# A change to a kernel

A Trainium2 kernel in Tile for eight cores. Each change is traced through the code before it is run; then its result is given, and at the end why.

## The inputs

From the reference program:

~~~python
D_MODEL = 2048
BATCH = 1
SEQ = 256
DEPTH = 2
N_MEM = 256
GRID_W = 64
HEAD_DIM = 128
MIX_WIDTH = D_MODEL
MEM_HEADS = 4
MEM_WIDTH = MEM_HEADS * HEAD_DIM
TOK_WIDTH = MIX_WIDTH - MEM_WIDTH
CHUNK = 128
A_GROUPS = TOK_WIDTH // HEAD_DIM
A_GROUP_DIM = HEAD_DIM
Q_HEADS = TOK_WIDTH // HEAD_DIM
KV_HEADS = 4
Q_PER_KV = Q_HEADS // KV_HEADS
KV_WIDTH = KV_HEADS * HEAD_DIM
Q_BLOCK = 128
ROPE_THETA = 10000.0
ROPE_PAIRS = HEAD_DIM // 4
D_FF = ((8 * D_MODEL // 3 + 255) // 256) * 256
N_MIXERS = 2
N_A = (DEPTH + 1) // 2
N_B = DEPTH // 2
EPS = 1e-6
kernel_name = "hybrid_gmlp_axial_gqa_memory_encoder"
_drawn_inputs = setup_float32
def setup_float32(seed: int = 0) -> dict:
    key = jax.random.key(0)
    ks = jax.random.split(key, 20)
    f32 = jnp.float32
    def nrm(k, shape, fan_in):
        return jax.random.normal(k, shape, f32) * (fan_in ** -0.5)
    def gain(k, shape):
        return 1.0 + 0.02 * jax.random.normal(k, shape, f32)
    return {
        "x": jax.random.normal(ks[0], (BATCH, SEQ, D_MODEL), f32),
        "mem": jax.random.normal(ks[1], (BATCH, N_MEM, D_MODEL), f32),
        "g_mix": gain(ks[2], (DEPTH, D_MODEL)),
        "g_ffn": gain(ks[3], (DEPTH, D_MODEL)),
        "w_in_a": nrm(ks[4], (N_A, D_MODEL, 2 * TOK_WIDTH + MEM_WIDTH), D_MODEL),
        "g_v_a": gain(ks[5], (N_A, TOK_WIDTH)),
        "w_spatial": nrm(ks[6], (N_A, A_GROUPS, CHUNK, CHUNK), CHUNK),
        "b_spatial": 0.02 * jax.random.normal(ks[7], (N_A, A_GROUPS, CHUNK), f32),
        "w_in_b": nrm(ks[8], (N_B, D_MODEL, TOK_WIDTH + 2 * KV_WIDTH + MEM_WIDTH), D_MODEL),
        "g_q_b": gain(ks[9], (N_B, HEAD_DIM)),
        "g_k_b": gain(ks[10], (N_B, HEAD_DIM)),
        "g_mem": gain(ks[11], (DEPTH, D_MODEL)),
        "w_mem_kv": nrm(ks[12], (DEPTH, D_MODEL, 2 * MEM_WIDTH), D_MODEL),
        "g_mq": gain(ks[13], (DEPTH, HEAD_DIM)),
        "g_mk": gain(ks[14], (DEPTH, HEAD_DIM)),
        "w_out": nrm(ks[15], (DEPTH, MIX_WIDTH, D_MODEL), MIX_WIDTH),
        "w_gate_up": nrm(ks[16], (DEPTH, D_MODEL, 2 * D_FF), D_MODEL),
        "w_down": nrm(ks[17], (DEPTH, D_FF, D_MODEL), D_FF),
    }
def setup_float32(seed=0):
    import zlib
    import numpy as np
    out = dict(_drawn_inputs(seed))
    spreads = {}
    factors = {'g_mix': 3.162,
     'g_ffn': 3.025,
     'g_v_a': 4.681,
     'b_spatial': 4.845,
     'g_q_b': 8.0,
     'g_k_b': 8.0,
     'g_mem': 8.0,
     'g_mq': 8.0,
     'g_mk': 8.0}
    for name, (base, spread) in spreads.items():
        noise = np.random.default_rng([zlib.crc32(name.encode()), seed]).standard_normal(out[name].shape)
        drawn = base * np.exp(spread * noise) if base else spread * noise
        out[name] = __import__('jax').numpy.asarray(drawn.astype(out[name].dtype))
    for name, factor in factors.items():
        out[name] = (out[name] * factor).astype(out[name].dtype)
    return out
def setup_inputs():
    return {k: jnp.asarray(v).astype(jnp.bfloat16) for k, v in setup_float32(0).items()}
~~~

## The kernel

This version passes the check below. Parts that the changes do not touch are left out, as marked.

~~~python
import numpy as np
import concourse.bass as bass
from concourse import mybir
from concourse.masks import make_identity
AX = ("core_a", "core_b", "hbm")
GROUPS = [list(range(8))]
BF = mybir.dt.bfloat16
F32 = mybir.dt.float32
H = mybir.dt.float16
AF = mybir.ActivationFunctionType
ALU = mybir.AluOpType
EPS = 1e-6
PACE_US = 2.4
DEP = mybir.DependencyInfo(mybir.DependencyClass.Sync, mybir.DependencyReason.DATA)
D = 2048
FF = 5632
FL = FF // 8
CH = ((0, 384), (384, 320))
FT = ((0, 128), (128, 128), (256, 128), (384, 112), (496, 112), (608, 96))
def input_shard_spec():
    return {
        "x": (None, None, AX),
        "mem": (None, None, AX),
        "g_mix": (None, AX),
        "g_ffn": (None, AX),
        "w_out": (None, None, AX),
        "w_down": (None, None, AX),
        "w_mem_kv": (None, AX, None),
        "g_mem": (None, AX),
    }
def rope_tables():
    t = np.arange(256)
    freqs = 10000.0 ** (-np.arange(32, dtype=np.float32) / 32)
    ar = (t // 64).astype(np.float32)[:, None] * freqs
    ac = (t % 64).astype(np.float32)[:, None] * freqs
    ang = np.concatenate([ar, ar, ac, ac], axis=-1)
    cos, sin = np.cos(ang), np.sin(ang).reshape(256, 2, 2, 32).copy()
    sin[:, :, 0] *= -1.0
    tab = np.stack([cos.reshape(256, 128), sin.reshape(256, 128)], axis=1)
    return tab.astype(np.float32)
def kernel(tc, ins, outs):
    nc = tc.nc
    out = outs[0]
    ve, se, te, gp = nc.vector, nc.scalar, nc.tensor, nc.gpsimd
# ... lines 45 to 50 left out
    vp64 = nc.vector.snap(vpar * 64)
# ... lines 52 to 61 left out
    ):
        def mm(name="mm"):
            return mmp.tile([128, 512], F32, name=name, tag="mm")
        def tr(cols=512, dt=H):
            return trp.tile([128, cols], dt, name="tr", tag="tr")
        paced = []
        held = []
        def hold(ins):
            held.append(ins)
        def wload(out, in_, us=None):
            d = nc.sync.dma_start(out=out, in_=in_)
            if us is None:
                us = 2.0 / 333e3
                for v in out.shape:
                    us *= v
                if 2 * out.shape[-1] < 512:
                    us *= 2
            start = paced[-1][1] if paced else 0.0
            for (_, e, prev) in reversed(paced):
                if e <= start - PACE_US:
                    tc.add_manual_dep(d.ins, prev.ins.name, DEP, reason="pace")
                    break
            while held:
                tc.add_manual_dep(d.ins, held.pop().ins.name, DEP, reason="hold")
            paced.append((start, start + us, d))
            return d
        x_own = ap.tile([128, 2, 256], BF, name="x_own", tag="red", bufs=2)
        nc.sync.dma_start(out=x_own[:], in_=ins["x"][0].rearrange("(h p) c -> p h c", p=128))
        rows_a = cp.tile([4, 128], BF, name="rows_a")
        nc.scalar.dma_start(out=rows_a[:], in_=ins["g_mix"].rearrange("l (k p) -> (l k) p", p=128))
        m_own = ap.tile([128, 2, 256], BF, name="m_own", tag="red", bufs=2)
        nc.sync.dma_start(out=m_own[:], in_=ins["mem"][0].rearrange("(h p) c -> p h c", p=128))
        act_warm = cp.tile([128, 1], F32, name="act_warm")
        ve.memset(act_warm[:], 0.0)
        def warm(func):
            se.activation(out=act_warm[:], in_=act_warm[:], func=func)
        warm(AF.Gelu)
        rows_f = cp.tile([4, 128], BF, name="rows_f")
        nc.scalar.dma_start(out=rows_f[:], in_=ins["g_ffn"].rearrange("l (k p) -> (l k) p", p=128))
        rows_m = cp.tile([4, 128], BF, name="rows_m")
        nc.scalar.dma_start(out=rows_m[:], in_=ins["g_mem"].rearrange("l (k p) -> (l k) p", p=128))
        rows_q = cp.tile([4, 128], BF, name="rows_q")
        nc.scalar.dma_start(out=rows_q[0:2, :], in_=ins["g_mq"][:, :])
        nc.scalar.dma_start(out=rows_q[2:4, :], in_=ins["g_mk"][:, :])
        def kview(w):
            return w.rearrange("(k p) c -> p k c", p=128)
        wa = kview(ins["w_in_a"][0])
        w_in_a = wp.tile([128, 16, 640], BF, name="w_in_a", tag="w_in", bufs=1)
        def load_in_a(k0, k1):
            for (o, n, off) in ((0, 256, pid * 192), (256, 256, pid * 192 + 1536), (512, 128, j * 128 + 3072)):
                d = wload(w_in_a[:, k0:k1, o:o + n], wa[:, k0:k1, bass.ds(off, n)])
            return d
        def load_in_b():
            wb = kview(ins["w_in_b"][0])
            t = wp.tile([128, 16, 640], BF, name="w_in_b", tag="w_in", bufs=1)
            kv = ((384, 128, j * 128 + 1536), (512, 128, j * 128 + 2048))
            qs = ((0, 256, j * 384 + par * 128), (256, 128, j * 128 + 2560))
            for part, k0 in [(part, k0) for part in (kv, qs) for k0 in range(0, 16, 4)]:
                for (o, n, off) in part:
                    wload(t[:, k0:k0 + 4, o:o + n], wb[:, k0:k0 + 4, bass.ds(off, n)])
            return t
        def load_kv(l):
            t = wp.tile([128, 2, 1024], BF, name=f"w_kv{l}", tag="w_kv", bufs=1)
            for i in range(2):
                wload(t[:, i, :], ins["w_mem_kv"][l][128 * i:128 * i + 128, :])
            return t
        w_kv = [load_kv(0), None]
        def load_wout(l):
            t = wp.tile([128, 16, 256], BF, name=f"w_out{l}", tag="w_out", bufs=1)
            v = t[:].rearrange("p (r s) c -> p r s c", s=2)
            w = ins["w_out"][l]
            if l == 0:
                tok = w[0:1536, :].rearrange("(r s) c -> s r c", s=192)
                for r in (0, 4):
                    wload(v[:, r:r + 4, 0, :], tok[0:128, r:r + 4])
                wload(v[0:64, :, 1, :], tok[128:192])
            else:
                tok = w[0:1536, :].rearrange("(m s) c -> s m c", s=384)
                vm = t[:].rearrange("p (m e s) c -> p m e s c", e=2, s=2)
                for e in range(2):
                    wload(vm[:, :, e, 0, :], tok[256 * e:256 * e + 128])
                for e in range(2):
                    wload(vm[0:64, :, e, 1, :], tok[128 + 64 * e:192 + 64 * e])
            wload(v[64:128, :, 1, :], w[1536:2048, :].rearrange("(r p) c -> p r c", p=64))
            return t
        def load_gu(l, ci, gi, kh, ks=(0, 4)):
            src = kview(ins["w_gate_up"][l])
            o, n = CH[ci]
            t = gu[l].get((ci, kh, gi)) or wp.tile([128, 8, 384], BF, name=f"gu{l}_{ci}{gi}{kh}", tag="gu", bufs=7)
            for k in ks:
                wload(t[:, k:k + 4, 0:n], src[:, 8 * kh + k:8 * kh + k + 4, bass.ds(pid * FL + (gi * FF + o), n)])
            gu[l][ci, kh, gi] = t
        GU = [(ci, gi, kh) for ci in range(2) for gi in range(2) for kh in range(2)]
        def load_wd(l):
            src = ins["w_down"][l].rearrange("(r f) c -> f r c", f=FL)
            ts = []
            for i, (o, n) in enumerate(FT):
                t = wp.tile([128, 8, 256], BF, name=f"wd{l}_{i}", tag="wd", bufs=6)
                for r in (0, 4):
                    wload(t[0:n, r:r + 4, :], src[o:o + n, r:r + 4, :])
                ts.append(t)
            return ts
        ident = cp.tile([128, 128], BF, name="ident")
        make_identity(nc, ident[:])
        ident_h = cp.tile([128, 128], H, name="ident_h")
        ve.tensor_copy(out=ident_h[:], in_=ident[:])
        ident_f = cp.tile([128, 128], F32, name="ident_f")
        ve.tensor_copy(out=ident_f[:], in_=ident[:])
        ones = cp.tile([128, 1], BF, name="ones")
        ve.memset(ones[:], 1.0)
        neghalf = cp.tile([128, 8], F32, name="neghalf")
        ve.memset(neghalf[:], -0.5)
        ones8 = cp.tile([128, 8], F32, name="ones8")
        ve.memset(ones8[:], 1.0)
        eps_t = cp.tile([128, 1], F32, name="eps_t")
        ve.memset(eps_t[:], EPS)
        wk = cp.tile([128, 512], BF, name="wk")
        gp.memset(wk[:], 0.5)
        def keep(n):
            p = mm()
            for _ in range(n):
                te.matmul(p[:], lhsT=ident[:], rhs=wk[:], start=True, stop=True)
        def power(o, s, w):
            gp.tensor_tensor(out=o, in0=s, in1=neghalf[:, 0:w], op=ALU.pow)
        def sum8(o, in_, n):
            jk = ap.tile([128, 8], F32, name="jk8", bufs=2)
            ve.tensor_tensor_reduce(out=jk[:], in0=in_, in1=ones8[:], scale=1.0 / n, scalar=EPS, op0=ALU.mult, op1=ALU.add,
                                    accum_out=o)
        evx = [[ap.tile([128, 8, 129], F32, name=f"evx{b}{h}") for h in range(2)] for b in range(2)]
        evm = [ap.tile([128, 8, 97], F32, name=f"evm{h}") for h in range(2)]
        eva = [[ap.tile([FT[3 * ci][1], 8, 384], H, name=f"eva{h}{ci}") for ci in range(2)] for h in range(2)]
        evmix = [e[0][:].rearrange("p r f -> p (r f)")[:, 0:2048].rearrange("p (r f) -> p r f", r=8) for e in eva]
        aT = [[ap.tile([FT[3 * ci][1], 384], H, name=f"aT{h}{ci}") for ci in range(2)] for h in range(2)]
        for h in range(2):
            gp.memset(aT[h][1][96:112, 256:384], 0.0)
        evrv = [ap.tile([128, 8, 1], F32, name=f"evrv{h}") for h in range(2)]
        xT = ap.tile([128, 2, 256], F32, name="xT")
        shared = [t[:] for t in (*evx[0], *evx[1], *evm, *evrv, *eva[0], *eva[1])]
        with tc.collective(replica_groups=GROUPS, shared_outs=shared, sems=29) as cc:
            nsem = [0]
            def bcast(dst, src, kind="repeat"):
                sem = cc.sems[nsem[0]]
                nsem[0] += 1
                pat = "R p f -> S p R f" if kind == "repeat" else "R p S f -> S p R f"
                inc = cc.remote_dma_broadcast_einops(dst[:], src[:], remote_sem=sem, **{kind: pat})
                cc.wait_inc(sem, inc, acquire=[dst[:]])
            def stats(ev, name, col=128):
                r = ap.tile([128, 1], F32, name=name, bufs=2)
                sum8(r[:], ev[:, :, col], D)
                power(r[:], r[:], 1)
                r2 = ap.tile([128, 1], F32, name=name + "s", bufs=2)
                ve.tensor_scalar(out=r2[:], in0=r[:], scalar1=128.0 ** -0.5, scalar2=None, op0=ALU.mult)
                return r, r2
            def xtile(ev, kt):
                R, i = divmod(kt, 2)
                return ev[:, R, 64 * i:64 * i + 64].bitcast(H)
            def payload():
                t = ap.tile([128, 129], F32, name="pay", bufs=4)
                return t, t[:].bitcast(H)
            def own_stats(own, h, pay_t):
                junk = ap.tile([128, 256], BF, name="junk", bufs=2)
                se.activation(out=junk[:], in_=own[:, h, :], func=AF.Square, accum_out=pay_t[:, 128:129])
            load_in_a(0, 2)
            gT = cp.tile([128, 8], F32, name="gT")
# ... lines 226 to 249 left out
            gM = cp.tile([128, 4], F32, name="gM")
# ... lines 251 to 253 left out
            mgT = ap.tile([128, 2, 2, 256], H, name="mgT")
# ... lines 255 to 257 left out
            mss = ap.tile([128, 2], F32, name="mss")
            for h in range(2):
                junk = ap.tile([128, 256], BF, name="junk", bufs=2)
# ... lines 261 to 263 left out
            def mem_kv(l, h, between=None):
                pk = ap.tile([128, 8, 97], F32, name="pk", tag="pd", bufs=2)
                pq = pk[:].bitcast(H).rearrange("p (j q) c -> p j q c", q=2)
                ps = [mm(), mm()]
                for n in range(2):
                    for i in range(2):
                        te.matmul(ps[n][:], lhsT=mgT[:, l, i, 128 * h:128 * h + 128], rhs=w_kv[l][:, i, 512 * n:512 * n + 512],
                                  start=(i == 0), stop=(i == 1))
                if between:
                    between()
                ve.tensor_copy(out=pk[:, :, 96], in_=mss[:, h:h + 1].to_broadcast([128, 8]))
                k4 = ps[0][:].rearrange("p (j c) -> p j c", j=4)
                ve.tensor_copy(out=pq[:, :, 0, 0:128], in_=k4)
                se.activation(out=pq[:, :, 1, 0:128], in_=k4, func=AF.Copy)
                v4 = ps[1][:].rearrange("p (j q c) -> p j q c", j=4, q=2)
                if h == 0:
                    ve.tensor_copy(out=pq[:, :, :, 128:192], in_=v4)
                else:
                    se.activation(out=pq[:, :, :, 128:192], in_=v4, func=AF.Copy)
                return pk
            def mem_send(h, pk):
                bcast(evm[h], pk, "rearrange")
# ... lines 286 to 290 left out
            gcomb = cp.tile([128, 2], F32, name="gcomb")
# ... lines 292 to 294 left out
            gqk_m = cp.tile([128, 4], F32, name="gqk_m")
# ... lines 296 to 301 left out
            wsp = cp.tile([128, 2, 128], BF, name="wsp")
            nc.sync.dma_start(out=wsp[:], in_=ins["w_spatial"][0].rearrange("g t s -> t g s")[:, bass.ds(g0, 2), :])
            brow = cp.tile([2, 128], BF, name="brow")
            nc.sync.dma_start(out=brow[:], in_=ins["b_spatial"][0][bass.ds(g0, 2), :])
            gv = cp.tile([128, 192], BF, name="gv")
            nc.sync.dma_start(out=gv[:], in_=ins["g_v_a"][0][bass.ds(pid * 192, 192)].partition_broadcast(128))
            ind_d = nc.inline_tensor(np.repeat(np.eye(2, dtype=np.float32), 128, axis=1), name="ind2")
            ind_f = cp.tile([2, 192], F32, name="ind_f")
# ... lines 310 to 315 left out
            rt = ap.tile([128, 2, 2, 128], F32, name="rt", tag="yt")
            gqk = cp.tile([128, 2, 128], BF, name="gqk")
            rtab = cp.tile([128, 2, 2, 3, 128], F32, name="rtab")
# ... lines 319 to 324 left out
            def send_x(h, jt, state, gcol, ev, src):
                if jt == 0:
                    state["pay"] = payload()
                    state["sq"] = ap.tile([128, 2, 128], BF, name="sq", bufs=2)
                pay_t, pay = state["pay"]
                xs = xT[:, jt, 128 * h:128 * h + 128]
                ve.tensor_tensor(out=xs, in0=xs, in1=src, op=ALU.add)
                se.activation(out=state["sq"][:, jt, :], in_=xs, func=AF.Square)
                last = ve.tensor_scalar(out=pay[:, 128 * jt:128 * jt + 128], in0=xs,
                                        scalar1=gT[:, gcol + jt:gcol + jt + 1], scalar2=None, op0=ALU.mult)
                def fin():
                    p = tr(2, F32)
                    for i in range(2):
                        te.matmul(p[:, 0:1], lhsT=state["sq"][:, i, :], rhs=ones[:], start=(i == 0), stop=(i == 1))
                    c = se.activation(out=pay_t[:, 128:129], in_=p[:, 0:1], func=AF.Copy)
                    bcast(ev, pay_t)
                    return c
                return last, fin
            rmem = []
            def mem_take(l):
                if not rmem:
                    rmem.extend(stats(evm[h], f"rmem{h}", 96) for h in range(2))
                p = mm()
                for h in range(2):
                    for R in range(8):
                        te.matmul(p[:, 256 * h:256 * h + 192], lhsT=ident_h[:], rhs=evm[h][:, R, 0:96].bitcast(H),
                                  start=(R == 0), stop=(R == 7))
                ss = ap.tile([128, 2], F32, name="kms", bufs=1)
                vm = ap.tile([128, 2, 64], H, name="vm", bufs=2)
                junk = ap.tile([128, 256], BF, name="junk", bufs=2)
                for h in range(2):
                    se.activation(out=junk[:, 0:128], in_=p[:, 256 * h:256 * h + 128], func=AF.Square, scale=rmem[h][1][:],
                                  accum_out=ss[:, h:h + 1])
                se.activation(out=ss[:], in_=ss[:], func=AF.Identity, bias=eps_t[:])
                power(ss[:], ss[:], 2)
                for h in range(2):
                    se.activation(out=vm[:, h, :], in_=p[:, 256 * h + 128:256 * h + 192], func=AF.Copy, scale=rmem[h][0][:])
                return p, ss, vm
            def mem_keys(l, p, ss):
                kh = ap.tile([128, 2, 128], H, name="kmh", bufs=1)
                for h in range(2):
                    ve.tensor_scalar(out=kh[:, h, :], in0=p[:, 256 * h:256 * h + 128], scalar1=rmem[h][0][:],
                                     scalar2=ss[:, h:h + 1], op0=ALU.mult, op1=ALU.mult)
                return kh
            def mem_keys_t(l, kh):
                kmT = ap.tile([128, 2, 128], H, name="kmT", bufs=2)
                t = tr()
                for h in range(2):
                    te.transpose(t[:, 128 * h:128 * h + 128], kh[:, h, :], ident_h[:])
                ve.tensor_scalar(out=kmT[:].rearrange("p a b -> p (a b)"), in0=t[:, 0:256], scalar1=gcomb[:, l:l + 1],
                                 scalar2=None, op0=ALU.mult)
                return kmT
            def probs(parts, scs, n):
                sm = ap.tile([128, n], F32, name=f"sm{n}", bufs=2)
                nb = ap.tile([128, n], F32, name=f"nb{n}", bufs=2)
                prs = []
                i = 0
                for s, k in parts:
# ... lines 383 to 386 left out
                    for q in range(k):
                        pr = ap.tile([128, 256], H, name="pr", bufs=6)
# ... lines 389 to 393 left out
            def norm_diag(sm, i):
                dg = ap.tile([128, 128], H, name="dg", bufs=4)
                ve.tensor_scalar(out=dg[:], in0=ident_h[:], scalar1=sm[:, i:i + 1], scalar2=None, op0=ALU.mult)
                return dg
            def out_proj(l, h, gcol, other=None):
                state = {}
                for jt in range(2):
                    p = mm()
                    for kt in range(16):
                        R, i = divmod(kt, 2)
                        if other and (jt, kt) == (0, 8):
                            other()
                        te.matmul(p[:, 0:128], lhsT=w_out[l][:, kt, 128 * jt:128 * jt + 128],
                                  rhs=evmix[h][:, R, 128 * i:128 * i + 128], start=(kt == 0), stop=(kt == 15))
                    last = send_x(h, jt, state, gcol, evx[1][h], p[:, 0:128])
                return last
            def gate_up(l, ci, h, ev, r, between=None):
# ... lines 411 to 418 left out
                s = ap.tile([128, 384], H, name="s", bufs=2)
                a = ap.tile([128, 384], H, name="a", bufs=2)
                se.activation(out=s[:, 0:n], in_=ps[0][:, 0:n], func=AF.Silu, scale=r[0][:])
                ve.scalar_tensor_tensor(out=a[:, 0:n], in0=ps[1][:, 0:n], scalar=r[0][:], in1=s[:, 0:n], op0=ALU.mult, op1=ALU.mult)
                def send():
                    p = tr()
                    for i in range(3):
                        o, w = FT[3 * ci + i]
                        te.transpose(p[0:w, 128 * i:128 * i + 128], a[:, o - CH[ci][0]:o - CH[ci][0] + w], ident_h[:])
                    if ci == 0:
                        ve.tensor_copy(out=aT[h][0][:], in_=p[:, 0:384])
                    else:
                        ve.tensor_copy(out=aT[h][1][0:112, 0:256], in_=p[0:112, 0:256])
                        se.activation(out=aT[h][1][0:96, 256:384], in_=p[0:96, 256:384], func=AF.Copy)
                    bcast(eva[h][ci], aT[h][ci])
                return send
            def ftiles(ci):
                for i in range(3):
                    for R in range(8):
                        yield i, R, FT[3 * ci + i][1]
            def down_x(l, h, jt, ci, p, other=None):
                for n, (i, R, kk) in enumerate(ftiles(ci)):
                    if other and n == 10:
                        other()
                    te.matmul(p[:, 0:128], lhsT=wd[l][3 * ci + i][0:kk, R, 128 * jt:128 * jt + 128],
                              rhs=eva[h][ci][0:kk, R, 128 * i:128 * i + 128], start=(ci == 0 and n == 0), stop=(ci == 1 and n == 23))
            def down_tok(l, h, c0, c1, ci, p, other=None):
                for n, (i, R, kk) in enumerate(ftiles(ci)):
                    if other and n == 11:
                        other()
                    te.matmul(p[:, 0:c1 - c0], lhsT=eva[h][ci][0:kk, R, 128 * i:128 * i + 128],
                              rhs=wd[l][3 * ci + i][0:kk, R, c0:c1], start=(ci == 0 and n == 0), stop=(ci == 1 and n == 23))
            def ffn_up(l, ev, r, mid):
                pend = None
                for ci in range(2):
                    for h in range(2):
                        pend = gate_up(l, ci, h, ev[h], r[h], pend)
                        if (ci, h) == (0, 1):
                            mid()
                return pend
            zp, zq = [mm(), mm()], [mm(), mm()]
            def z0(k0, k1):
                for kt in range(k0, k1):
                    for h in range(2):
                        te.matmul(zp[h][:, 0:384].rearrange("p (a b) -> p a b", a=2), lhsT=xtile(evx[0][h], kt),
                                  rhs=w_in_a[:, kt, 0:512].rearrange("p (a b) -> p a b", a=2)[:, :, 0:192],
                                  start=(kt == 0), stop=(kt == 15))
                        te.matmul(zq[h][:, 0:128], lhsT=xtile(evx[0][h], kt), rhs=w_in_a[:, kt, 512:640],
                                  start=(kt == 0), stop=(kt == 15))
# ... lines 468 to 474 left out
            wspT = cp.tile([128, 3, 128], BF, name="wspT")
# ... lines 476 to 481 left out
            ind = cp.tile([2, 192], BF, name="ind")
# ... lines 483 to 486 left out
            qb = ap.tile([128, 2, 128], H, name="qb")
            ssq = ap.tile([128, 2], F32, name="ssq")
            for h in range(2):
                v = ap.tile([128, 192], H, name="vb", bufs=2)
                se.activation(out=v[:], in_=zp[h][:, 192:384], func=AF.Gelu, scale=rx[h][0][:])
                sv = ap.tile([128, 1], F32, name="sv", bufs=2)
                junk = ap.tile([128, 256], BF, name="junk", bufs=2)
# ... lines 494 to 496 left out
            for h in range(2):
                u = ap.tile([128, 192], H, name="ub", bufs=2)
# ... lines 499 to 506 left out
            qT0 = ap.tile([128, 2, 128], H, name="qT0")
            ve.tensor_copy(out=qT0[:].rearrange("p a b -> p (a b)"), in_=t[:, 0:256])
            junk = ap.tile([128, 128], BF, name="junkv", bufs=1)
# ... lines 510 to 520 left out
            for h in range(2):
                t = ap.tile([128, 192], F32, name="vg", bufs=2)
# ... lines 523 to 525 left out
            for h in range(2):
# ... lines 527 to 529 left out
                u = ap.tile([128, 256], H, name="uT", bufs=2)
# ... lines 531 to 533 left out
            mp = [ap.tile([128, 256], H, name="mp", bufs=2) for h in range(2)]
            rvs = []
            for h in range(2):
                rv = ap.tile([128, 1], F32, name="rv", bufs=2)
# ... lines 538 to 549 left out
            for h in range(2):
                vn = ap.tile([128, 192], H, name="vn", bufs=2)
                ve.tensor_scalar(out=vn[:], in0=vg[h][:], scalar1=rvs[h][:], scalar2=None, op0=ALU.mult)
                vns.append(vn)
            pT = ap.tile([128, 4, 128], H, name="pT2", tag="pT3", bufs=2)
            se.activation(out=pT[:].rearrange("p a b -> p (a b)"), in_=pTp[:], func=AF.Copy)
            for h in range(2):
# ... lines 557 to 567 left out
                last = se.activation(out=mp[h][64:128, 128:256], in_=pm[64:128, 0:128], func=AF.Copy)
                bcast(evmix[h], mp[h])
            hold(last)
            load_gu(0, *GU[2])
            load_gu(0, *GU[3], ks=(0,))
            warm(AF.Silu)
            pk1 = [mem_kv(1, 0)]
            last, fin = out_proj(0, 0, 4)
            hold(last)
            load_gu(0, *GU[3], ks=(4,))
            last, fin = out_proj(0, 1, 4, fin)
            hold(last)
            for g in GU[4:]:
                load_gu(0, *g)
            wd = [load_wd(0), None]
            w_in_b = load_in_b()
            pk1.append(mem_kv(1, 1, fin))
            r1 = [stats(evx[1][h], f"rx{h}") for h in range(2)]
            for h in range(2):
                mem_send(h, pk1[h])
            def mid0():
                for i in range(3):
                    g = gqk[:, i // 2, :]
                    for h in range(2):
                        ve.tensor_tensor(out=rtab[:, h, 0, i, :], in0=rt[:, h, 0, :], in1=g, op=ALU.mult)
                        s4 = rtab[:, h, 1, i, :].rearrange("p (b s f) -> p b s f", b=2, s=2)
                        r4 = rt[:, h, 1, :].rearrange("p (b s f) -> p b s f", b=2, s=2)
                        g4 = g.rearrange("p (b s f) -> p b s f", b=2, s=2)
                        for s_ in range(2):
                            ve.tensor_tensor(out=s4[:, :, s_, :], in0=r4[:, :, s_, :], in1=g4[:, :, 1 - s_, :], op=ALU.mult)
            send = ffn_up(0, evx[1], r1, mid0)
            pa = [mm(), mm()]
            down_x(0, 0, 0, 0, pa[0])
            send()
            warm(AF.Exp)
            st = {}
            down_x(0, 0, 1, 0, pa[1])
            down_x(0, 0, 0, 1, pa[0])
            send_x(0, 0, st, 2, evx[0][0], pa[0][:, 0:128])
            down_x(0, 0, 1, 1, pa[1])
            _, fin = send_x(0, 1, st, 2, evx[0][0], pa[1][:, 0:128])
            st = {}
            for jt in range(2):
                p = mm()
                down_x(0, 1, jt, 0, p, fin if jt == 0 else None)
                down_x(0, 1, jt, 1, p)
                _, finB = send_x(1, jt, st, 2, evx[0][1], p[:, 0:128])
            rx2 = [stats(evx[0][0], "rx0")]
            kT = ap.tile([128, 2, 128], H, name="kT")
            vt = ap.tile([128, 2, 128], H, name="vt")
            def z_kv(h, others={}):
                p = mm()
                for kt in range(16):
                    if kt in others:
                        others[kt]()
                    te.matmul(p[:, 0:256], lhsT=xtile(evx[0][h], kt), rhs=w_in_b[:, kt, 384:640], start=(kt == 0), stop=(kt == 15))
                return p
            def z_q(h, others={}):
                p = mm()
                for kt in range(16):
                    if kt in others:
                        others[kt]()
                    te.matmul(p[:, 0:384], lhsT=xtile(evx[0][h], kt), rhs=w_in_b[:, kt, 0:384], start=(kt == 0), stop=(kt == 15))
                return p
            def rope(h, y, i0, i1, yt):
                yr, t2 = yt[:, 0], yt[:, 1]
                ve.tensor_tensor(out=yr[:, i0:i1, :].rearrange("p a b -> p (a b)"), in0=y,
                                 in1=rtab[:, h, 0, i0:i1, :].rearrange("p a b -> p (a b)"), op=ALU.mult)
                y4 = y.rearrange("p (b s f) -> p b s f", s=2, f=32)
                t4 = t2[:, i0:i1, :].rearrange("p i (b s f) -> p (i b) s f", s=2, f=32)
                s4 = rtab[:, h, 1, i0:i1, :].rearrange("p i (b s f) -> p (i b) s f", s=2, f=32)
                for s_ in range(2):
                    ve.tensor_tensor(out=t4[:, :, s_, :], in0=y4[:, :, 1 - s_, :], in1=s4[:, :, s_, :], op=ALU.mult)
            def elem_k(h, p):
                r, r2 = rx2[h]
                sk = ap.tile([128, 1], F32, name="ssk", bufs=2)
                junk = ap.tile([128, 256], BF, name="junk", bufs=2)
                se.activation(out=junk[:, 0:128], in_=p[:, 0:128], func=AF.Square, scale=r2[:], accum_out=sk[:])
                se.activation(out=sk[:], in_=sk[:], func=AF.Identity, bias=eps_t[:])
                power(sk[:], sk[:], 1)
                yt = ap.tile([128, 2, 3, 128], F32, name="yt", tag="yt")
                rope(h, p[:, 0:128], 2, 3, yt)
                se.activation(out=vt[:, h, :], in_=p[:, 128:256], func=AF.Copy, scale=r[:])
                qk = ap.tile([128, 3, 128], H, name="qk", bufs=2)
                ve.tensor_tensor(out=yt[:, 0, 2, :], in0=yt[:, 0, 2, :], in1=yt[:, 1, 2, :], op=ALU.add)
                ve.tensor_scalar(out=qk[:, 2, :], in0=yt[:, 0, 2, :], scalar1=r[:], scalar2=sk[:], op0=ALU.mult, op1=ALU.mult)
                return qk, yt
            def elem_q(h, p, qk, yt):
                r, r2 = rx2[h]
                qm = ap.tile([128, 128], H, name="qm", bufs=2)
                ss = ap.tile([128, 3], F32, name="ssq3", bufs=2)
                junk = ap.tile([128, 256], BF, name="junk", bufs=2)
                rope(h, p[:, 0:256], 0, 2, yt)
                ve.tensor_tensor(out=qk[:, 0:2, :], in0=yt[:, 0, 0:2, :], in1=yt[:, 1, 0:2, :], op=ALU.add)
                se.activation(out=qm[:], in_=p[:, 256:384], func=AF.Copy)
                for c in range(3):
                    se.activation(out=junk[:, 0:128], in_=p[:, 128 * c:128 * c + 128], func=AF.Square, scale=r2[:],
                                  accum_out=ss[:, c:c + 1])
                se.activation(out=ss[:], in_=ss[:], func=AF.Identity, bias=eps_t[:])
                power(ss[:], ss[:], 3)
                return qm, ss
            def q_scale(h, ss):
                sc = ap.tile([128, 3], F32, name="sc3", bufs=2)
                ve.tensor_scalar(out=sc[:], in0=ss[:], scalar1=rx2[h][1][:], scalar2=None, op0=ALU.mult)
                return sc
            def trans_k(h, qk):
                t = tr()
                te.transpose(t[:, 0:128], qk[:, 2, :], ident_h[:])
                ve.tensor_copy(out=kT[:, h, :], in_=t[:, 0:128])
            def trans_q(h, qk, qm):
                t = tr()
                te.transpose(t[:, 0:128], qk[:, 0, :], ident_h[:])
                te.transpose(t[:, 128:256], qk[:, 1, :], ident_h[:])
                te.transpose(t[:, 256:384], qm[:], ident_h[:])
                qT = ap.tile([128, 3, 128], H, name="qT", bufs=2)
                se.activation(out=qT[:].rearrange("p a b -> p (a b)"), in_=t[:, 0:384], func=AF.Copy)
                return qT
            def scores(qT):
                s, s2 = mm(), mm()
                for i in range(2):
                    te.matmul(s[:, 256 * i:256 * i + 256], lhsT=qT[:, i, :], rhs=kT[:].rearrange("p a b -> p (a b)"),
                              start=True, stop=True)
                te.matmul(s2[:, 0:256], lhsT=qT[:, 2, :], rhs=kmT1[:].rearrange("p a b -> p (a b)"), start=True, stop=True)
                return s, s2
            pk0 = z_kv(0, {4: lambda: hold(finB())})
            w_out[1] = load_wout(1)
            for g in GU[:4]:
                load_gu(1, *g)
            k0 = elem_k(0, pk0)
            kp1, ks1, vm1 = mem_take(1)
            pq0 = z_q(0)
            rx2.append(stats(evx[0][1], "rx1"))
            trans_k(0, k0[0])
            q0 = elem_q(0, pq0, *k0)
            pk1 = z_kv(1)
            kh1 = mem_keys(1, kp1, ks1)
            sc0 = q_scale(0, q0[1])
            k1 = elem_k(1, pk1)
            late = {}
            def mid_q():
                late["kmT"] = mem_keys_t(1, kh1)
                late["qT"] = trans_q(0, k0[0], q0[0])
            pq1 = z_q(1, {10: mid_q})
            kmT1, qT0 = late["kmT"], late["qT"]
            trans_k(1, k1[0])
            vh = ap.tile([128, 2, 64], H, name="vh")
            ve.tensor_copy(out=vh[:], in_=vt[:, :, bass.ds(vp64, 64)])
            def maxes(parts, sc):
                nb = ap.tile([128, 3], F32, name="nb3", bufs=2)
                i = 0
                for s, k in parts:
                    ve.tensor_reduce(out=nb[:, i:i + k], in_=s.rearrange("p (a b) -> p a b", a=k),
                                     axis=mybir.AxisListType.X, op=ALU.max)
                    ve.scalar_tensor_tensor(out=nb[:, i:i + k], in0=nb[:, i:i + k], scalar=-1.0, in1=sc[:, i:i + k],
                                            op0=ALU.mult, op1=ALU.mult)
                    i += k
                return nb
            def exps(parts, sc, nb):
                sm = ap.tile([128, 3], F32, name="sm3", bufs=2)
                prs = []
                for s, k in parts:
                    for q in range(k):
                        i = len(prs)
                        pr = ap.tile([128, 256], H, name="pr", bufs=6)
                        se.activation(out=pr[:], in_=s[:, 256 * q:256 * q + 256], func=AF.Exp, scale=sc[:, i:i + 1],
                                      bias=nb[:, i:i + 1], accum_out=sm[:, i:i + 1])
                        prs.append(pr)
                return prs, sm
            def normalise(prs, sm):
                ve.reciprocal(out=sm[:], in_=sm[:])
                pa, pb = tr(512, F32), tr(512, F32)
                for i in range(3):
                    dg = norm_diag(sm, i)
                    for kc in range(2):
                        o = (pa, pb)[i // 2][:, 256 * (i % 2) + 128 * kc:256 * (i % 2) + 128 * kc + 128]
                        te.matmul(o, lhsT=prs[i][:, 128 * kc:128 * kc + 128], rhs=dg[:], start=True, stop=True)
                pT = ap.tile([128, 3, 2, 128], H, name="pT3", bufs=2)
                ve.tensor_copy(out=pT[:, 0].rearrange("p a b -> p (a b)"), in_=pa[:, bass.ds(vp256, 256)])
                se.activation(out=pT[:, 2].rearrange("p a b -> p (a b)"), in_=pb[:, 0:256], func=AF.Copy)
                ve.tensor_copy(out=pT[:, 1].rearrange("p a b -> p (a b)"), in_=pa[:, bass.ds(vq256, 256)])
                return pT
            def values(pT):
                p = mm()
                for kc in range(2):
                    te.matmul(p[:, 0:128], lhsT=vt[:, kc, :], rhs=pT[:, 0, kc, :], start=(kc == 0), stop=(kc == 1))
                for kc in range(2):
                    te.matmul(p[64:128, 128:256], lhsT=vm1[:, kc, :], rhs=pT[:, 2, kc, :], start=(kc == 0), stop=(kc == 1))
                for kc in range(2):
                    te.matmul(p[0:64, 128:256], lhsT=vh[:, kc, :], rhs=pT[:, 1, kc, :], start=(kc == 0), stop=(kc == 1))
                return p
            def send_mix(h, p):
                mp = ap.tile([128, 256], H, name="mp", bufs=2)
                last = ve.tensor_copy(out=mp[:], in_=p[:, 0:256])
                bcast(evmix[h], mp)
                return last
            s0 = scores(qT0)
            parts0 = [(s0[0][:], 2), (s0[1][:, 0:256], 1)]
            nb0 = maxes(parts0, sc0)
            qr1 = ap.tile([128, 384], H, name="qr1")
            se.activation(out=qr1[:], in_=pq1[:, 0:384], func=AF.Copy)
            prs0 = exps(parts0, sc0, nb0)
            qk1, yt1 = k1
            rr = ap.tile([128, 1], F32, name="rr")
            ve.tensor_tensor(out=rr[:], in0=rx2[1][1][:], in1=rx2[1][1][:], op=ALU.mult)
            rope(1, pq1[:, 0:256], 0, 2, yt1)
            ve.tensor_tensor(out=qk1[:, 0:2, :], in0=yt1[:, 0, 0:2, :], in1=yt1[:, 1, 0:2, :], op=ALU.add)
            ss1 = ap.tile([128, 3], F32, name="ssq3", bufs=2)
            junk = ap.tile([128, 256], BF, name="junk", bufs=2)
            for c in range(3):
                sl = pq1[:, 128 * c:128 * c + 128]
                ve.tensor_tensor_reduce(out=junk[:, 0:128], in0=sl, in1=qr1[:, 128 * c:128 * c + 128], scale=rr[:], scalar=EPS, op0=ALU.mult,
                                        op1=ALU.add, accum_out=ss1[:, c:c + 1])
            power(ss1[:], ss1[:], 3)
            qT1 = trans_q(1, qk1, qr1[:, 256:384])
            pT0 = normalise(*prs0)
            s1 = scores(qT1)
            parts1 = [(s1[0][:], 2), (s1[1][:, 0:256], 1)]
            sc1 = q_scale(1, ss1)
            p0 = values(pT0)
            nb1 = maxes(parts1, sc1)
            send_mix(0, p0)
            prs1 = exps(parts1, sc1, nb1)
            warm(AF.Silu)
            keep(4)
            pT1 = normalise(*prs1)
            hold(send_mix(1, values(pT1)))
            for g in GU[4:6]:
                load_gu(1, *g)
            keep(4)
            _, fin = out_proj(1, 0, 6)
            last, fin = out_proj(1, 1, 6, fin)
            hold(last)
            for g in GU[6:]:
                load_gu(1, *g)
            wd[1] = load_wd(1)
            keep(2)
            fin()
            r3 = [stats(evx[1][h], f"rx{h}") for h in range(2)]
            xtok = ap.tile([128, 2, 256], F32, name="xtok", tag="yt")
            def mid1():
                for h in range(2):
                    p = tr(256, F32)
                    for jt in range(2):
                        te.transpose(p[:, 128 * jt:128 * jt + 128], xT[:, jt, 128 * h:128 * h + 128], ident_f[:])
                    ve.tensor_copy(out=xtok[:, h, :], in_=p[:])
            def finish(h, p, c0, c1):
                n = (c1 - c0) // 2
                fo = ap.tile([128, n], F32, name=f"fo{n}", bufs=2)
                ve.tensor_tensor(out=fo[:].bitcast(BF), in0=p[:, 0:c1 - c0], in1=xtok[:, h, c0:c1], op=ALU.add)
                bcast(evx[0][h][:, :, c0 // 2:c1 // 2], fo)
            def store(h):
                evf = evx[0][h][:, :, 0:128].bitcast(BF)
                nc.sync.dma_start(out=out[0, 128 * h:128 * h + 128, :].rearrange("p (r f) -> p r f", r=8), in_=evf)
# ... lines 821 to 834 left out
~~~

## The check

Each version is built for the chip and then run in the instruction-level simulator with its race detector on. The run must end, and the outputs must be finite and agree with the reference within bounds. A version can fail by a data race, a semaphore race, a deadlock, NaN or inf, wrong values, a read of memory that it has not written, or a refusal by the build. The simulator fills memory that was never written with NaN and refuses most reads of bytes that still belong to an earlier tile. Tile gives a tile its slot at its first write; tiles of one tag take their slots in the order in which the code first writes them, while other ready work may be reordered; a deadlock over slots is found when the kernel is built.

## Change 1, to the kernel above

~~~diff
--- before.py
+++ after.py
@@ -111,15 +111,13 @@
             for (o, n, off) in ((0, 256, pid * 192), (256, 256, pid * 192 + 1536), (512, 128, j * 128 + 3072)):
                 d = wload(w_in_a[:, k0:k1, o:o + n], wa[:, k0:k1, bass.ds(off, n)])
             return d
-        def load_in_b():
+        def load_in_b(t, n0, n1):
             wb = kview(ins["w_in_b"][0])
-            t = wp.tile([128, 16, 640], BF, name="w_in_b", tag="w_in", bufs=1)
             kv = ((384, 128, j * 128 + 1536), (512, 128, j * 128 + 2048))
             qs = ((0, 256, j * 384 + par * 128), (256, 128, j * 128 + 2560))
-            for part, k0 in [(part, k0) for part in (kv, qs) for k0 in range(0, 16, 4)]:
-                for (o, n, off) in part:
-                    wload(t[:, k0:k0 + 4, o:o + n], wb[:, k0:k0 + 4, bass.ds(off, n)])
-            return t
+            pieces = [(p, k0) for part in (kv, qs) for k0 in range(0, 16, 4) for p in part]
+            for (o, n, off), k0 in pieces[n0:n1]:
+                wload(t[:, k0:k0 + 4, o:o + n], wb[:, k0:k0 + 4, bass.ds(off, n)])
         def load_kv(l):
             t = wp.tile([128, 2, 1024], BF, name=f"w_kv{l}", tag="w_kv", bufs=1)
             for i in range(2):
@@ -580,7 +578,8 @@
             for g in GU[4:]:
                 load_gu(0, *g)
             wd = [load_wd(0), None]
-            w_in_b = load_in_b()
+            w_in_b = wp.tile([128, 16, 640], BF, name="w_in_b", tag="w_in", bufs=1)
+            load_in_b(w_in_b, 0, 10)
             pk1.append(mem_kv(1, 1, fin))
             r1 = [stats(evx[1][h], f"rx{h}") for h in range(2)]
             for h in range(2):
@@ -611,7 +610,9 @@
                 p = mm()
                 down_x(0, 1, jt, 0, p, fin if jt == 0 else None)
                 down_x(0, 1, jt, 1, p)
-                _, finB = send_x(1, jt, st, 2, evx[0][1], p[:, 0:128])
+                last, finB = send_x(1, jt, st, 2, evx[0][1], p[:, 0:128])
+            hold(last)
+            load_in_b(w_in_b, 10, 16)
             rx2 = [stats(evx[0][0], "rx0")]
             kT = ap.tile([128, 2, 128], H, name="kT")
             vt = ap.tile([128, 2, 128], H, name="vt")
@@ -631,10 +632,10 @@
                 return p
             def rope(h, y, i0, i1, yt):
                 yr, t2 = yt[:, 0], yt[:, 1]
-                ve.tensor_tensor(out=yr[:, i0:i1, :].rearrange("p a b -> p (a b)"), in0=y,
+                ve.tensor_tensor(out=yr.rearrange("p a b -> p (a b)"), in0=y,
                                  in1=rtab[:, h, 0, i0:i1, :].rearrange("p a b -> p (a b)"), op=ALU.mult)
                 y4 = y.rearrange("p (b s f) -> p b s f", s=2, f=32)
-                t4 = t2[:, i0:i1, :].rearrange("p i (b s f) -> p (i b) s f", s=2, f=32)
+                t4 = t2.rearrange("p i (b s f) -> p (i b) s f", s=2, f=32)
                 s4 = rtab[:, h, 1, i0:i1, :].rearrange("p i (b s f) -> p (i b) s f", s=2, f=32)
                 for s_ in range(2):
                     ve.tensor_tensor(out=t4[:, :, s_, :], in0=y4[:, :, 1 - s_, :], in1=s4[:, :, s_, :], op=ALU.mult)
@@ -645,27 +646,32 @@
                 se.activation(out=junk[:, 0:128], in_=p[:, 0:128], func=AF.Square, scale=r2[:], accum_out=sk[:])
                 se.activation(out=sk[:], in_=sk[:], func=AF.Identity, bias=eps_t[:])
                 power(sk[:], sk[:], 1)
-                yt = ap.tile([128, 2, 3, 128], F32, name="yt", tag="yt")
+                yt = ap.tile([128, 2, 1, 128], F32, name="yk")
                 rope(h, p[:, 0:128], 2, 3, yt)
                 se.activation(out=vt[:, h, :], in_=p[:, 128:256], func=AF.Copy, scale=r[:])
                 qk = ap.tile([128, 3, 128], H, name="qk", bufs=2)
-                ve.tensor_tensor(out=yt[:, 0, 2, :], in0=yt[:, 0, 2, :], in1=yt[:, 1, 2, :], op=ALU.add)
-                ve.tensor_scalar(out=qk[:, 2, :], in0=yt[:, 0, 2, :], scalar1=r[:], scalar2=sk[:], op0=ALU.mult, op1=ALU.mult)
-                return qk, yt
-            def elem_q(h, p, qk, yt):
-                r, r2 = rx2[h]
+                ve.tensor_tensor(out=yt[:, 0, 0, :], in0=yt[:, 0, 0, :], in1=yt[:, 1, 0, :], op=ALU.add)
+                ve.tensor_scalar(out=qk[:, 2, :], in0=yt[:, 0, 0, :], scalar1=r[:], scalar2=sk[:], op0=ALU.mult, op1=ALU.mult)
+                return qk
+            def rope_q(h, p, qk):
+                yt = ap.tile([128, 2, 2, 128], F32, name="yt", tag="yt")
+                rope(h, p[:, 0:256], 0, 2, yt)
+                ve.tensor_tensor(out=qk[:, 0:2, :], in0=yt[:, 0], in1=yt[:, 1], op=ALU.add)
+            def elem_q(h, p, qk):
+                rope_q(h, p, qk)
                 qm = ap.tile([128, 128], H, name="qm", bufs=2)
+                se.activation(out=qm[:], in_=p[:, 256:384], func=AF.Copy)
+                return qm, squares(h, p)
+            def squares(h, p):
+                r2 = rx2[h][1]
                 ss = ap.tile([128, 3], F32, name="ssq3", bufs=2)
                 junk = ap.tile([128, 256], BF, name="junk", bufs=2)
-                rope(h, p[:, 0:256], 0, 2, yt)
-                ve.tensor_tensor(out=qk[:, 0:2, :], in0=yt[:, 0, 0:2, :], in1=yt[:, 1, 0:2, :], op=ALU.add)
-                se.activation(out=qm[:], in_=p[:, 256:384], func=AF.Copy)
                 for c in range(3):
                     se.activation(out=junk[:, 0:128], in_=p[:, 128 * c:128 * c + 128], func=AF.Square, scale=r2[:],
                                   accum_out=ss[:, c:c + 1])
                 se.activation(out=ss[:], in_=ss[:], func=AF.Identity, bias=eps_t[:])
                 power(ss[:], ss[:], 3)
-                return qm, ss
+                return ss
             def q_scale(h, ss):
                 sc = ap.tile([128, 3], F32, name="sc3", bufs=2)
                 ve.tensor_scalar(out=sc[:], in0=ss[:], scalar1=rx2[h][1][:], scalar2=None, op0=ALU.mult)
@@ -689,29 +695,6 @@
                               start=True, stop=True)
                 te.matmul(s2[:, 0:256], lhsT=qT[:, 2, :], rhs=kmT1[:].rearrange("p a b -> p (a b)"), start=True, stop=True)
                 return s, s2
-            pk0 = z_kv(0, {4: lambda: hold(finB())})
-            w_out[1] = load_wout(1)
-            for g in GU[:4]:
-                load_gu(1, *g)
-            k0 = elem_k(0, pk0)
-            kp1, ks1, vm1 = mem_take(1)
-            pq0 = z_q(0)
-            rx2.append(stats(evx[0][1], "rx1"))
-            trans_k(0, k0[0])
-            q0 = elem_q(0, pq0, *k0)
-            pk1 = z_kv(1)
-            kh1 = mem_keys(1, kp1, ks1)
-            sc0 = q_scale(0, q0[1])
-            k1 = elem_k(1, pk1)
-            late = {}
-            def mid_q():
-                late["kmT"] = mem_keys_t(1, kh1)
-                late["qT"] = trans_q(0, k0[0], q0[0])
-            pq1 = z_q(1, {10: mid_q})
-            kmT1, qT0 = late["kmT"], late["qT"]
-            trans_k(1, k1[0])
-            vh = ap.tile([128, 2, 64], H, name="vh")
-            ve.tensor_copy(out=vh[:], in_=vt[:, :, bass.ds(vp64, 64)])
             def maxes(parts, sc):
                 nb = ap.tile([128, 3], F32, name="nb3", bufs=2)
                 i = 0
@@ -757,43 +740,56 @@
                 return p
             def send_mix(h, p):
                 mp = ap.tile([128, 256], H, name="mp", bufs=2)
-                last = ve.tensor_copy(out=mp[:], in_=p[:, 0:256])
+                last = se.activation(out=mp[:], in_=p[:, 0:256], func=AF.Copy)
                 bcast(evmix[h], mp)
                 return last
-            s0 = scores(qT0)
+            pk0 = z_kv(0, {4: finB})
+            w_out[1] = load_wout(1)
+            for g in GU[:5]:
+                load_gu(1, *g)
+            k0 = elem_k(0, pk0)
+            kp1, ks1, vm1 = mem_take(1)
+            rx2.append(stats(evx[0][1], "rx1"))
+            trans_k(0, k0)
+            kh1 = mem_keys(1, kp1, ks1)
+            pk1 = z_kv(1)
+            k1 = elem_k(1, pk1)
+            pq0 = z_q(0)
+            kmT1 = mem_keys_t(1, kh1)
+            vh = ap.tile([128, 2, 64], H, name="vh")
+            ve.tensor_copy(out=vh[:], in_=vt[:, :, bass.ds(vp64, 64)])
+            q0 = elem_q(0, pq0, k0)
+            sc0 = q_scale(0, q0[1])
+            late = {}
+            def mid_q():
+                trans_k(1, k1)
+                late["qT"] = trans_q(0, k0, q0[0])
+            def mid_s():
+                late["s"] = scores(late["qT"])
+            pq1 = z_q(1, {7: mid_q, 12: mid_s})
+            s0 = late["s"]
             parts0 = [(s0[0][:], 2), (s0[1][:, 0:256], 1)]
             nb0 = maxes(parts0, sc0)
-            qr1 = ap.tile([128, 384], H, name="qr1")
-            se.activation(out=qr1[:], in_=pq1[:, 0:384], func=AF.Copy)
+            rope_q(1, pq1, k1)
             prs0 = exps(parts0, sc0, nb0)
-            qk1, yt1 = k1
-            rr = ap.tile([128, 1], F32, name="rr")
-            ve.tensor_tensor(out=rr[:], in0=rx2[1][1][:], in1=rx2[1][1][:], op=ALU.mult)
-            rope(1, pq1[:, 0:256], 0, 2, yt1)
-            ve.tensor_tensor(out=qk1[:, 0:2, :], in0=yt1[:, 0, 0:2, :], in1=yt1[:, 1, 0:2, :], op=ALU.add)
-            ss1 = ap.tile([128, 3], F32, name="ssq3", bufs=2)
-            junk = ap.tile([128, 256], BF, name="junk", bufs=2)
-            for c in range(3):
-                sl = pq1[:, 128 * c:128 * c + 128]
-                ve.tensor_tensor_reduce(out=junk[:, 0:128], in0=sl, in1=qr1[:, 128 * c:128 * c + 128], scale=rr[:], scalar=EPS, op0=ALU.mult,
-                                        op1=ALU.add, accum_out=ss1[:, c:c + 1])
-            power(ss1[:], ss1[:], 3)
-            qT1 = trans_q(1, qk1, qr1[:, 256:384])
+            qm1 = ap.tile([128, 128], H, name="qm", bufs=2)
+            se.activation(out=qm1[:], in_=pq1[:, 256:384], func=AF.Copy)
+            qT1 = trans_q(1, k1, qm1)
+            ss1 = squares(1, pq1)
             pT0 = normalise(*prs0)
             s1 = scores(qT1)
             parts1 = [(s1[0][:], 2), (s1[1][:, 0:256], 1)]
             sc1 = q_scale(1, ss1)
             p0 = values(pT0)
             nb1 = maxes(parts1, sc1)
-            send_mix(0, p0)
+            hold(send_mix(0, p0))
+            load_gu(1, *GU[5])
             prs1 = exps(parts1, sc1, nb1)
             warm(AF.Silu)
             keep(4)
             pT1 = normalise(*prs1)
-            hold(send_mix(1, values(pT1)))
-            for g in GU[4:6]:
-                load_gu(1, *g)
-            keep(4)
+            p1 = values(pT1)
+            send_mix(1, p1)
             _, fin = out_proj(1, 0, 6)
             last, fin = out_proj(1, 1, 6, fin)
             hold(last)
~~~

### Trace

1. The hunks in order.
 - `load_in_b(t, n0, n1)`: piece list over the `w_in_b` tile, which the caller now makes; tag `w_in`, 1 buffer.
 - Call site: pieces 0 to 10 are issued early.
 - End of layer-0 down: `hold(last)`, then pieces 10 to 16.
 - `rope`: writes the whole of `yt` instead of `i0:i1`.
 - `elem_k`: new tile `yk` [128,2,1,128]. New `rope_q` uses tag `yt` with [128,2,2,128]; new `squares`; `elem_q` is rebuilt from these.
 - Attention sequence: moved below `send_mix` and reordered; `scores` for h=0 goes inside `z_q(1)`. `qr1`, `rr` and the vector reduce go away.
 - `send_mix`: copy moved from `ve` to `se`. GU split becomes 5/1/2; one `keep(4)` is removed.

2. Are all pieces of `w_in_b` written before use? `pieces` runs over kv for k0=0,4,8,12 with two parts each (indices 0 to 7), then qs likewise (8 to 15). `[0:10]` gives all kv plus both qs parts at k0=0; `[10:16]` gives qs at k0=4, 8, 12. kv covers columns 384:512 and 512:640. qs covers 0:256 and 256:384. `z_kv` reads 384:640 and `z_q` reads 0:384. Both calls stand after `load_in_b(w_in_b, 10, 16)` in code, so each read has an earlier writer for every kt from 0 to 15. The late writes touch no column that `z_kv` reads.

3. Can the sync queue lock up on the new hold? `last` is the `ve.tensor_scalar` that `send_x(1, 1, ...)` returns. It needs `down_x(0, 1, ...)`, hence `wd[0]` and `eva`. The `wd[0]` loads precede the held DMA, and nothing that leads to `last` reads w_in_b pieces 10 to 15. The first user of those is `z_q(0)`, later. The old hold on the copy inside `finB()` is dropped; `{4: finB}` still calls it, and its return value is ignored. That hold carried no data dependency for `w_out[1]`, whose slot is released by `out_proj(0, ...)`. No cycle arises.

4. GU slots, seven in tag `gu`. Layer 0 writes tiles 0 to 7 and layer 1 tiles 8 to 15. `GU[:5]` makes tiles 8 to 12, taking the slots of tiles 1 to 5; `GU[5]` is tile 13 on tile 6's slot; `GU[6:]` are 14 and 15 on tiles 7 and 8. Tiles 1 to 7 are read only by layer 0's `gate_up`, which comes before its down phase. Tile 15 waits for tile 8, a layer-1 (0,0,0) weight, as before the change. `hold(send_mix(0, p0))` ties tile 13 to an activation that needs no GU weight. Every index 0 to 7 is loaded once.

5. Shapes in `rope`. For K: y is [128,128], `yr` is [128,1,128] flattened to 128, and `rtab[:, h, 0, 2:3, :]` gives 128. `t4` from [128,1,128] is [128,2,2,32]; `s4` likewise. For Q: y has 256 columns, `yr` [128,2,128] gives 256, and rtab 0:2 gives 256; t4 is [128,4,2,32]. The adds read `yt[:, 0, 0, :]` and `yt[:, 1, 0, :]`, both fully written by the multiply and the two `s_` trips. In `rope_q`, `yt[:, 0]` and `yt[:, 1]` are [128,2,128], as is `qk[:, 0:2, :]`. Shapes agree.

6. Slots of the scratch tiles. `yk` is written by `elem_k(0)`, read last by the `tensor_scalar` into `qk[:, 2, :]`, then rewritten by `elem_k(1)`. Even one buffer suffices, since nothing later reads the first. Tag `yt` goes rt, `rope_q(0)`, `rope_q(1)`, `xtok`; rt's last read is in `mid0`. `qk`, `qm`, `ssq3` and `sc3` each have two buffers for two tiles. Space: tag `yt` falls from 3072 to 2048 bytes, `yk` adds 1024, and `qr1`'s 768 disappear, so nothing grows.

7. Names before reads. `elem_k(1)` uses `rx2[1]`; `rx2.append(...)` stands before it. `scores` reads `kmT1`, assigned before `z_q(1)` starts. It also reads all of `kT`: half 0 comes from `trans_k(0, k0)` and half 1 from `trans_k(1, k1)` in `mid_q` at kt=7, ahead of `mid_s` at kt=12. `late["qT"]` is set at kt=7. `vh` reads both halves of `vt`, after `elem_k(1)`. `k0` and `k1` are now the `qk` tile, and `trans_k`, `trans_q` and `elem_q` index it so. `values` uses `vm1` and `vh`, both set before it.

8. PSUM slots. First writes of tag `mm` in order: pk0 (1), mem_take (2), pk1 (3), pq0 (4), pq1 (5), s and s2 of h=0 (6, 7), scores of h=1 (8, 9), p0 (10), keep (11), p1 (12). The `mm` count is left out. Could 6 or 7 wait on something behind the unfinished `z_q(1)`? The readers of 1 to 4 are `elem_k(0)`, `mem_take` with `mem_keys`, `elem_k(1)` and `elem_q(0)`; none needs pq1, so with four slots the interleave still proceeds. Slot 5's readers are `rope_q(1)`, the `qm1` copy and `squares(1)`, and none needs tiles 8 to 12. For `tr`, trans_k(1) and trans_q(0) are drained by plain copies, while `normalise` makes two tiles as before; `qT1`'s copy waits only on the transposes and frees one.

9. Bank state and collisions. The matmuls of `mid_q` and `mid_s` fall inside pq1's accumulation. The Trainium skill's PSUM page says `first_mm` clears bits only within one 2 KiB bank and the written quadrants; the nested tiles are other tiles in other banks, so pq1's sum survives. `rope_q(1)` on the vector engine and `qm1` and `squares` on the scalar engine all read pq1's bank. The same PSUM page calls simultaneous reads a collision, but these tiles are ordered by bank-level dependency tracking, which serializes two engines on one bank. In `send_mix`, `se.activation` reads `p[:, 0:256]` from PSUM and writes fp16 SBUF, which is legal for that engine. `values` writes columns 0:128 on all partitions and 128:256 in both halves before it.

10. Values. The old h=1 squares computed sum(x·x·rr) + EPS with rr = r2². `squares(1, pq1)` sums Square(r2·x), adds `eps_t`, then takes the power -0.5: the same quantity, on the route h=0 already used. `sc1` still multiplies by r2. `junk` holds a discarded product; the accumulator is separate fp32.

11. Cross-core reuse. `evmix[h]` aliases `eva[h][0]`. A peer's `send_mix(0, p0)` depends on `s0`, hence on both halves of `kT`, hence on `evx[0][0]` and `evx[0][1]` from every core. A core sends its `evx[0][1]` payload only after its `down_x(0, 1, ...)` matmuls, and PE matmuls complete in program order, so all its `eva` reads are finished. The last broadcast into `evx[0]` comes after layer-1 `eva` from all cores, downstream of both mixes; mix 1 depends on pq1, so `z_q(1)` is done. Moving h=0's scores into `z_q(1)` lets mix 0 leave earlier, but mix 0 overwrites only `eva[0][0]`, already drained. Broadcast calls keep their order (finB, mix 0, mix 1), so their `cc.sems` indices stay as before, and their number is unchanged.

12. Weighing. No suspicion led to a failure. The riskiest new access is `scores` at kt=12 reading `kT`, `kmT1` and qT from inside the pq1 accumulation; it is closed by `trans_k(1, k1)` and `late["qT"]` at kt=7 and by `kmT1 = mem_keys_t(1, kh1)` earlier. The remaining doubt is the left-out buffer counts, which step 8 tolerates down to four `mm` and two `tr`. The forecast is that the version passes.

Verdict before the run: it passes the check (chance of passing: 87 in 100).

### Result

The version passed the check.

## Why change 1 passed

A near version deadlocked:

~~~text
concourse.bass_interp.DeadlockException: Deadlock detected!
Tile yt_1308 (needed by I-1309, InstTensorTensor from kernel.py::635) is waiting for a slot of tag 'yt' (without tag= or offset=, a tile's tag is its name) of pool 'a' (bufs=1); all of that tag's slots are held by yt_1240.
If the tiles on a line above must be live at the same time, raise bufs= for their tag or give some of them another tag.
Core 0, ins I-1310, InstTensorTensor from kernel.py::641 deadlocked waiting for instruction I-1309, InstTensorTensor from kernel.py::635 to start in instruction I-1310
[cut]
~~~

From that version to this one (the hunks that bear on the fault; 2 others are left out):

~~~diff
--- before.py
+++ after.py
@@ -647,15 +647,18 @@
                 se.activation(out=sk[:], in_=sk[:], func=AF.Identity, bias=eps_t[:])
                 power(sk[:], sk[:], 1)
-                yt = ap.tile([128, 2, 3, 128], F32, name="yt", tag="yt")
+                yt = ap.tile([128, 2, 1, 128], F32, name="yk")
                 rope(h, p[:, 0:128], 2, 3, yt)
                 se.activation(out=vt[:, h, :], in_=p[:, 128:256], func=AF.Copy, scale=r[:])
                 qk = ap.tile([128, 3, 128], H, name="qk", bufs=2)
-                ve.tensor_tensor(out=yt[:, 0, 2, :], in0=yt[:, 0, 2, :], in1=yt[:, 1, 2, :], op=ALU.add)
-                ve.tensor_scalar(out=qk[:, 2, :], in0=yt[:, 0, 2, :], scalar1=r[:], scalar2=sk[:], op0=ALU.mult, op1=ALU.mult)
-                return qk, yt
-            def elem_q(h, p, qk, yt):
+                ve.tensor_tensor(out=yt[:, 0, 0, :], in0=yt[:, 0, 0, :], in1=yt[:, 1, 0, :], op=ALU.add)
+                ve.tensor_scalar(out=qk[:, 2, :], in0=yt[:, 0, 0, :], scalar1=r[:], scalar2=sk[:], op0=ALU.mult, op1=ALU.mult)
+                return qk
+            def rope_q(h, p, qk):
+                yt = ap.tile([128, 2, 2, 128], F32, name="yt", tag="yt")
+                rope(h, p[:, 0:256], 0, 2, yt)
+                ve.tensor_tensor(out=qk[:, 0:2, :], in0=yt[:, 0], in1=yt[:, 1], op=ALU.add)
+            def elem_q(h, p, qk):
+                rope_q(h, p, qk)
                 qm = ap.tile([128, 128], H, name="qm", bufs=2)
-                rope(h, p[:, 0:256], 0, 2, yt)
-                ve.tensor_tensor(out=qk[:, 0:2, :], in0=yt[:, 0, 0:2, :], in1=yt[:, 1, 0:2, :], op=ALU.add)
                 se.activation(out=qm[:], in_=p[:, 256:384], func=AF.Copy)
                 return qm, squares(h, p)
@@ -756,10 +759,10 @@
             vh = ap.tile([128, 2, 64], H, name="vh")
             ve.tensor_copy(out=vh[:], in_=vt[:, :, bass.ds(vp64, 64)])
-            q0 = elem_q(0, pq0, *k0)
+            q0 = elem_q(0, pq0, k0)
             sc0 = q_scale(0, q0[1])
             late = {}
             def mid_q():
-                trans_k(1, k1[0])
-                late["qT"] = trans_q(0, k0[0], q0[0])
+                trans_k(1, k1)
+                late["qT"] = trans_q(0, k0, q0[0])
             def mid_s():
                 late["s"] = scores(late["qT"])
@@ -768,11 +771,9 @@
             parts0 = [(s0[0][:], 2), (s0[1][:, 0:256], 1)]
             nb0 = maxes(parts0, sc0)
-            qk1, yt1 = k1
-            rope(1, pq1[:, 0:256], 0, 2, yt1)
-            ve.tensor_tensor(out=qk1[:, 0:2, :], in0=yt1[:, 0, 0:2, :], in1=yt1[:, 1, 0:2, :], op=ALU.add)
+            rope_q(1, pq1, k1)
             prs0 = exps(parts0, sc0, nb0)
             qm1 = ap.tile([128, 128], H, name="qm", bufs=2)
             se.activation(out=qm1[:], in_=pq1[:, 256:384], func=AF.Copy)
-            qT1 = trans_q(1, qk1, qm1)
+            qT1 = trans_q(1, k1, qm1)
             ss1 = squares(1, pq1)
             pT0 = normalise(*prs0)
~~~

The delicate place is tag `yt` of pool `a`, which the message gives as bufs=1.

In the near version `elem_k` made one three-part `yt` per half. `rope` in `elem_q` later wrote parts 0 and 1 of that same tile, so it stayed live until `elem_q`. The new order runs `k1 = elem_k(1, pk1)` before `q0 = elem_q(0, pq0, *k0)`. The second tile therefore needed the only slot while the first still awaited its Q part.

The message reports yt_1308 waiting on yt_1240 at I-1309. The message does not name the calls, but in the printed code of that version only `elem_k` names a tile `yt`, and it runs for half 0 and then half 1, so these are the tiles of `elem_k(1)` and `elem_k(0)`. Why `elem_q(0)` could not go first is likely that it lies behind the blocked vector work. The old kernel had the same long-lived tile, but its order, `elem_q(0, pq0, *k0)` before `k1 = elem_k(1, pk1)`, protected it.

Here `name="yk"` gives K its own tag, dead after the `tensor_scalar` into `qk[:, 2, :]`. `rope_q` makes and finishes its own `yt` before the next begins. The deciding rule, stated by the message, is that tiles live together need as many slots, or tags of their own. No chip run is shown.

The trace in hindsight. The forecast was right. Step 6 decided it: `yk` is last read by the `tensor_scalar` before `elem_k(1)` rewrites it, and the `yt` order is rt, `rope_q(0)`, `rope_q(1)`, `xtok`. Its sums recount: 3072 to 2048, 1024 added, 768 gone. For `yt` it listed the order without naming the add into `qk[:, 0:2, :]` that ends each `rope_q` tile's life. Step 12 ranked the `kT` read as riskiest, where the near run points to the slot. 

Step 8 rested on the left-out buffer counts of `mm` and `tr`; the pass settles that these slots suffice in this build. Step 4 took `gate_up` as the only reader, though it is partly left out.

To carry over. When a change moves one half's work ahead of the other's, list for each single-buffer tag the last access of the earlier tile, and check that it comes before the next tile's first write. A tile passed between two stages lives at least until its last access in the second stage.
